# A change to a kernel

A Trainium2 kernel in Tile for eight cores. Each change is traced through the code before it is run; then its result is given, and at the end why.

## The inputs

From the reference program:

~~~python
D_MODEL = 1024
BATCH = 1
SEQ = 512
DEPTH = 2
N_MIXERS = 2
N_SSD = (DEPTH + 1) // 2
N_GMLP = DEPTH // 2
SSD_EXPAND = 2
SSD_INNER = SSD_EXPAND * D_MODEL
SSD_HEADDIM = 64
SSD_HEADS = SSD_INNER // SSD_HEADDIM
SSD_GROUPS = 8
SSD_STATE = 128
SSD_CONV_DIM = SSD_INNER + 2 * SSD_GROUPS * SSD_STATE
SSD_IN_DIM = 2 * SSD_INNER + 2 * SSD_GROUPS * SSD_STATE + SSD_HEADS
CONV_K = 4
CHUNK = 128
DT_MIN = 0.001
DT_MAX = 0.1
GMLP_INNER = 2 * D_MODEL
GMLP_GROUPS = 16
GMLP_GROUP_DIM = GMLP_INNER // GMLP_GROUPS
GMLP_CHUNK = 128
FFN_DIM = int(math.ceil((8 * D_MODEL / 3) / 256) * 256)
PLE_DIM = 256
RMS_EPS = 1e-6
LN_EPS = 1e-5
kernel_name = 'hybrid_ssd_gmlp_trunk'
_first_inputs = setup_float32
_narrow_inputs = setup_float32
~~~

The reference program's inputs, by name, type and shape, before any split over the cores:

~~~text
x: bfloat16 [1, 512, 1024]
p: bfloat16 [2, 1, 512, 256]
norm_mix: bfloat16 [2, 1024]
norm_ffn: bfloat16 [2, 1024]
ssd_w_in: bfloat16 [1, 1024, 6176]
ssd_conv_w: bfloat16 [1, 4, 4096]
ssd_conv_b: bfloat16 [1, 4096]
ssd_dt_bias: bfloat16 [1, 32]
ssd_a_log: bfloat16 [1, 32]
ssd_d: bfloat16 [1, 32]
ssd_norm_w: bfloat16 [1, 2048]
ssd_w_out: bfloat16 [1, 2048, 1024]
gmlp_w_in: bfloat16 [1, 1024, 4096]
gmlp_b_in: bfloat16 [1, 4096]
gmlp_ln_w: bfloat16 [1, 2048]
gmlp_ln_b: bfloat16 [1, 2048]
gmlp_w_s: bfloat16 [1, 16, 128, 128]
gmlp_b_s: bfloat16 [1, 16, 128]
gmlp_w_out: bfloat16 [1, 2048, 1024]
ffn_w_gate: bfloat16 [2, 1024, 2816]
ffn_w_up: bfloat16 [2, 1024, 2816]
ffn_w_down: bfloat16 [2, 2816, 1024]
ple_w_proj: bfloat16 [2, 256, 1024]
ple_norm: bfloat16 [2, 1024]
ple_gate_norm: bfloat16 [2, 1024]
ple_w_gate: bfloat16 [2, 1024, 1024]
final_norm: bfloat16 [1024]
~~~

## The kernel

This version passes the check below. Parts that the changes do not touch are left out, as marked.

~~~python
from concourse import mybir
import concourse.bass as bass
BF = mybir.dt.bfloat16
HF = mybir.dt.float16
F32 = mybir.dt.float32
ALU = mybir.AluOpType
ACT = mybir.ActivationFunctionType
AX = mybir.AxisListType
# ... lines 9 to 23 stand in the diff
            return 1200.0
        return 2400.0 if self.cols.get(k - 2, 0) < 3060 else 1950.0
    def span(self, ap):
        dims = ap.ap
        width = dims[0][0] or 1
        lo = ap.offset % width if isinstance(ap.offset, int) else 0
        return lo, lo + sum((n - 1) * st for st, n in dims[1:]) + 1
    def ready(self, ap):
        lo, hi = self.span(ap)
        w = self.writes.get(ap.name, {})
# ... lines 34 to 43 stand in the diff
                n *= 4
            dur = max(n / self.pe_rate(t), 0.026)
            k = int((t + 8.6) / 3.4133)
            self.cols[k] = self.cols.get(k, 0) + n
# ... lines 48 to 94 stand in the diff
    def __getattr__(self, op):
        f = getattr(self.real, op)
        def call(*a, **k):
            r = f(*a, **k)
            self.last = r
            if op in ("dma_start", "partition_id", "preload_act_table", "preload_act_table_set", "memset", "affine_select"):
                return r
            aps = [x for x in list(a) + [v for n, v in k.items() if n not in ("out", "accum_out")] if hasattr(x, "free_size")]
# ... lines 103 to 112 stand in the diff
    return {
        "ssd_dt_bias": (None, W8),
        "ssd_a_log": (None, W8),
# ... lines 116 to 127 left out
def kernel(tc, ins, outs):
    nc = tc.nc
    E = Steps()
    V, S, P, T = (Engine(E, r, e) for r, e in ((nc.vector, "DVE"), (nc.scalar, "ACT"), (nc.gpsimd, "POOL"), (nc.tensor, "PE")))
    out = outs[0]
    def dep(later, earlier):
# ... lines 134 to 139 left out
    with (
        tc.sbuf_pool(name="const", bufs=1) as cp,
        tc.sbuf_pool(name="common", bufs=3) as common,
        tc.psum_pool(name="ps", bufs=1) as ps,
    ):
        pools = [cp]
        late_cm = []
        tmp_cm = tc.sbuf_pool(name="tmp0", bufs=2)
        tmp0 = tmp_cm.__enter__()
        class wk:
            @staticmethod
            def tile(shape, dt, name):
                return (tmp0 if name in SSD_TILES else common if name in ROW_TILES else late_cm[1]).tile(shape, dt, name=name, bufs=BUFS.get(name, 2))
        early_cm = tc.sbuf_pool(name="early", bufs=1)
        ep = early_cm.__enter__()
        def ct(shape, dt=BF, name=None):
            return pools[-1].tile(shape, dt, name=name)
# ... lines 157 to 163 stand in the diff
        onesf = ct([128, 128], name="onesf")
        V.memset(onesf[:], 1.0)
        warm = ct([128, 256], name="warm")
        V.memset(warm[:], 0.0)
        ident = ct([128, 128], name="ident")
        P.affine_select(out=ident[:], in_=onesf[:], pattern=[[-1, 128]], compare_op=ALU.is_equal, fill=0.0, base=0, channel_multiplier=1)
        def D(out, in_):
# ... lines 171 to 173 left out
            E.move(out, None, n, 335e3 if run >= 512 else 180e3, 0.9, E.free["PE"] if E.live else 0.0)
# ... lines 175 to 180 left out
        S.dma_start(out=vr0[:], in_=r2(ins["norm_mix"][0:1, :]))
        S.dma_start(out=hv[:, 1, :], in_=ins["ssd_a_log"][0:1, :].to_broadcast((128, 4)))
        S.dma_start(out=hv[:, 0, :], in_=ins["ssd_dt_bias"][0:1, :].to_broadcast((128, 4)))
        S.preload_act_table_set("natural_log_exp_and_others")
# ... lines 185 to 203 left out
        D(out=hv[:, 2, :], in_=ins["ssd_d"][0:1, :].to_broadcast((128, 4)))
        wz = et([128, 8, 256], name="wz")
        D(out=wz[:], in_=w_in[:, bass.ds(pid * 256, 256)].rearrange("(k p) c -> p k c", p=128))
        wo = et([128, 2, 1024], name="wo")
        D(out=wo[:], in_=ins["ssd_w_out"][0].rearrange("(m p) c -> p m c", p=128))
# ... lines 209 to 221 left out
        P.affine_select(out=tri[:], in_=onesf[:], pattern=[[1, 128]], compare_op=ALU.is_ge, fill=0.0, base=0, channel_multiplier=-1)
        stri = ct([128, 128], name="stri")
        P.affine_select(out=stri[:], in_=onesf[:], pattern=[[-1, 128]], compare_op=ALU.is_gt, fill=0.0, base=0, channel_multiplier=1)
# ... lines 225 to 239 left out
        def load_ple(l):
            pp = ct([128, 2, 1024], name=f"wpp{l}")
# ... lines 242 to 257 left out
        a2a_d, ag_d, st_d, fin_d = {}, {}, {}, {}
# ... lines 259 to 271 left out
        with tc.collective(replica_groups=G, shared_outs=shared, sems=11 * NP) as cc:
            sems = list(cc.sems)
            def send(dst, src, **kw):
                sem = sems.pop(0)
                n = dst.partition_size() * dst.free_size() * (4 if str(dst.dtype).endswith("32") else 2)
                E.move(dst, src, n, 360e3, 0.45)
                inc = cc.remote_dma_broadcast_einops(dst, src, remote_sem=sem, **kw)
                cc.wait_inc(sem, inc, acquire=[dst])
# ... lines 280 to 282 left out
            def start_fillers():
                pw = pt([128, 256], F32, "t", "pt")
                def filler():
# ... lines 286 to 289 left out
            identh = ct([128, 128], HF, name="identh")
# ... lines 291 to 296 left out
            vec = ct([128, 68], F32, name="vec")
# ... lines 298 to 313 left out
            def x_stats(q):
                for j in (2 * q, 2 * q + 1):
                    sqx = wk.tile([128, 1024], BF, name="sqx")
# ... lines 317 to 331 left out
            def x_rsb(q):
                pb = pt([128, 256], F32, "s", "pss")
# ... lines 334 to 337 left out
            dD = et([128, 2, 128], HF, name="dD")
# ... lines 339 to 356 left out
            sm = ct([128, 4, 12], F32, name="sm")
# ... lines 358 to 372 left out
            def decay_da(v, na):
                V.scalar_tensor_tensor(dt[:], v[:], 0.0, na[:], ALU.max, ALU.add)
                V.tensor_tensor(dab[:], dt[:], bc4(aneg[:]), ALU.mult)
                pm = pt([128, 4, 12], F32, "s", "pss")
# ... lines 377 to 380 left out
            def decay_rh(j):
                rh = wk.tile([128, 4, 128], BF, name="rh")
                V.tensor_tensor(
                    rh[:],
                    tri[:].unsqueeze(1).to_broadcast((128, 4, 128)),
                    dab[:, j, :].unsqueeze(2).to_broadcast((128, 4, 128)),
                    ALU.mult,
                )
                return rh
            def decay_lm(j, rh):
                pl = pt([128, 512], F32, "s", "pss")
                T.matmul(pl[:], stri[:], rh[:], start=True, stop=True)
                S.activation(Lm[:, j, :], pl[:], ACT.Exp)
            def aneg_exp():
                S.activation(aneg[:], hv[:, 1, :], ACT.Exp)
            def aneg_neg():
                V.tensor_scalar(aneg[:], aneg[:], -1.0, None, ALU.mult)
            h = ct([128, 8, 64], F32, name="h")
            pT = ct([128, 4, 64], name="pT")
            def own_rows():
                px = pt([128, 8, 64], BF, "t", "pt")
                for o in range(8):
                    for j in range(4):
                        T.transpose(px[:, o, 16 * j : 16 * j + 16], xo[:, j, 128 * o : 128 * o + 128], ident[0:16, 0:16])
                V.tensor_copy(h[:], px[:])
                px = pt([128, 4, 64], BF, "t", "pt")
                for l in range(2):
                    for k in range(2):
                        for j in range(4):
                            T.transpose(px[:, 2 * l + k, 16 * j : 16 * j + 16], po[:, l, j, 128 * k : 128 * k + 128], ident[0:16, 0:16])
                V.tensor_copy(pT[:], px[:])
            xbc = et([128, 4, 512], HF, name="xbc")
            sz = et([128, 4, 256], F32, name="sz")
            yT = et([128, 2, 512], HF, name="yT")
            st = et([128, 4, 256], name="st")
            def in_xbc(q, c):
                t0, N = 256 * q, 256
                w = (wx[:, :, 0:128], wx[:, :, 128:256], wb[:], wc[:])[c]
                pp = pt([128, N])
                for k in range(8):
                    T.matmul(pp[:], w[:, k, :], hnT[:, k, t0 : t0 + N], start=k == 0, stop=k == 7)
                return pp
            def pre_evac(q, c, pp):
                V.tensor_tensor(pre[:, c, 3 + 256 * q : 259 + 256 * q], pp[:], rsb[:, 256 * q : 256 * q + 256], ALU.mult)
            def conv(q, c):
                t0, N = 256 * q, 256
                pp = pt([128, N])
                for t in range(4):
                    T.matmul(pp[:], dg[:, c, t, :], pre[:, c, t0 + t : t0 + t + N], start=t == 0, stop=t == 3)
                S.activation(xbc[:, c, t0 : t0 + N], pp[:], ACT.Silu, bias=vec1[:, 16 + c : 17 + c])
            def in_z(j):
                pp = pt([128, 256])
# ... lines 433 to 442 stand in the diff
                for c in range(3):
# ... lines 444 to 535 stand in the diff
                return sq
            def spread(rs, nt):
# ... lines 538 to 659 stand in the diff
                vv = wk.tile([128, 2, 256], F32, name="vv")
                bst = wk.tile([128, 2, 6], F32, name="bst")
                uu = wk.tile([128, 2, 256], BF, name="uu")
                def gather(jj):
# ... lines 664 to 698 stand in the diff
                agg = wk.tile([128, 2, 8, 6], F32, name="agg")
                V.tensor_copy(agg[:], st_d[q][:].rearrange("p r (j s) -> p j r s", s=6))
# ... lines 701 to 748 stand in the diff
            def front():
                x_stats(0)
                aneg_exp()
# ... lines 752 to 763 left out
                p0.append(in_xbc(0, 1))
# ... lines 765 to 767 left out
                p0.append(in_xbc(0, 2))
# ... lines 769 to 771 left out
                p0.append(in_xbc(0, 3))
# ... lines 773 to 779 left out
                S.preload_act_table(ACT.Silu)
                p1.append(in_xbc(1, 1))
                pre_evac(1, 0, p1[0])
                p1.append(in_xbc(1, 2))
                pre_evac(1, 1, p1[1])
# ... lines 785 to 824 stand in the diff
                yield from gmlp(q)
                yield from reduce_rows(2, q)
                yield from norm_send(2, q, nffn[1])
                yield from ffn(1, 2, 3, q)
                yield from reduce_rows(3, q)
                yield from ple(1, q)
                yield from final_rows(q)
            def switch():
                early_cm.__exit__(None, None, None)
                tmp_cm.__exit__(None, None, None)
                late_cm.append(tc.sbuf_pool(name="late", bufs=1, reuse_waits="tile"))
# ... lines 836 to 844 stand in the diff
                u = ct([128, 8, 352], name="wu1")
                d = ct([128, 3, 1024], name="wd1")
                pp = ct([128, 2, 1024], name="wpp1")
                pg = ct([128, 8, 1024], name="wpg1")
                gw.extend((wgi, wgo))
                wg.append(g), wu.append(u), wd.append(d), wpp.append(pp), wpg.append(pg)
                kp = lambda a: a.rearrange("(k p) c -> p k c", p=128)
                gin = ins["gmlp_w_in"][0]
                jobs = [
                    (wgi[:, :, 256:512], kp(gin[:, bass.ds(pid * 256 + 2048, 256)])),
                    (wgi[:, :, 0:256], kp(gin[:, bass.ds(pid * 256, 256)])),
                    (wgo[:], kp(ins["gmlp_w_out"][0])),
                    (pp[:], kp(ins["ple_w_proj"][1])),
                ]
                for t, n in ((g, "ffn_w_gate"), (u, "ffn_w_up")):
                    for i in range(2):
                        jobs.append((t[:, 4 * i : 4 * i + 4, :], kp(ins[n][1])[:, 4 * i : 4 * i + 4, :]))
                jobs.append((d[:, 0:2, :], kp(ins["ffn_w_down"][1][0:256, :])))
                jobs.append((d[0:96, 2, :], ins["ffn_w_down"][1][256:352, :]))
                for i in range(4):
                    jobs.append((pg[:, 2 * i : 2 * i + 2, :], kp(ins["ple_w_gate"][1])[:, 2 * i : 2 * i + 2, :]))
# ... lines 866 to 889 stand in the diff
            with tc.manual_schedule(engines={getattr(mybir.EngineType, e) for e in ("PE", "DVE", "Activation", "Pool", "SP")}):
                E.run()
            late_cm[0].__exit__(None, None, None)
~~~

## The check

Each version is built for the chip and then run in the instruction-level simulator with its race detector on. The run must end, and the outputs must be finite and agree with the reference within bounds. A version can fail by a data race, a semaphore race, a deadlock, NaN or inf, wrong values, a read of memory that it has not written, or a refusal by the build. The simulator fills memory that was never written with NaN and refuses most reads of bytes that still belong to an earlier tile. Tile gives a tile its slot at its first write; tiles of one tag take their slots in the order in which the code first writes them, while other ready work may be reordered; a deadlock over slots is found when the kernel is built.

## Change 1, to the kernel above

~~~diff
--- before.py
+++ after.py
@@ -9,15 +9,16 @@
 G = [list(range(8))]
 W8 = ("core_a", "core_b", "hbm")
 NP = 2
-BUFS = {"esq": 1, "ew": 1, "ot": 1, "rws": 1, "sqx": 1, "rwf": 1, "sg": 3, "g": 4, "gss": 4}
+BUFS = {"esq": 1, "ew": 1, "ot": 1, "rws": 1, "sqx": 1, "rwf": 1, "sg": 3, "g": 4, "gss": 4, "xd": 4, "wm": 4, "bt": 4, "xe": 3, "gs": 1}
 ROW_TILES = ("esq", "ew", "rws", "rwf", "a2s", "nsq", "nhw", "nrs", "hns")
 SSD_TILES = ("sqx", "rh", "dtv", "dtn", "cbm", "wm", "xd", "xe", "bt", "sd", "g", "y1", "gs", "gss", "gn")
-HOP = 0.12
+HOP = {"PE": 0.2, "DVE": 0.13, "ACT": 0.13, "POOL": 0.13}
 class Steps:
     def __init__(self):
         self.free = {"PE": 0.3, "DVE": 0.3, "ACT": 0.3, "POOL": 1.3, "DMA": 1.2}
         self.writes, self.live, self.done = {}, [], {}
-        self.end, self.cols, self.filler = 0.0, {}, None
+        self.end, self.cols, self.filler, self.cur = 0.0, {}, None, None
+        self.slots, self.held = {"a": [0.0] * 4, "t": [0.0] * 2, "s": [0.0] * 2}, {}
     def pe_rate(self, t):
         k = int((t + 8.6) / 3.4133)
         if self.cols.get(k - 1, 0) < 3060:
@@ -34,10 +35,9 @@
         if (lo, hi) in w:
             return w[lo, hi]
         return max((t for (a, b), t in w.items() if a < hi and b > lo), default=0.0)
-    def note(self, eng, op, outs, ins, dur=None, after=0.0):
+    def note(self, eng, op, outs, ins):
         n = outs[0].free_size()
-        dep = max([self.ready(a) for a in ins] + [0.0])
-        t = max(self.free[eng], dep + HOP if dep else 0.0, after)
+        t = max([self.free[eng]] + [self.ready(a) for a in ins])
         if eng == "PE":
             n = ins[-1].free_size() if op == "matmul" else n
             if str(ins[0].dtype).endswith("32"):
@@ -48,47 +48,68 @@
         elif eng == "DVE":
             dur = 0.07 + n * (0.00105 if op in ("tensor_tensor", "scalar_tensor_tensor", "tensor_copy") else 0.0008)
         elif eng == "ACT":
-            dur = 0.17 + n * 0.0007
-        elif eng == "POOL":
+            dur = 0.15 + n * 0.0007 + (0.1 if len(outs) > 1 else 0)
+        else:
             dur = 0.51 + 0.15 * (n - 1) if outs[0].ap[0][1] <= 128 and n <= 2 else 0.14 + n * 0.0017
         self.free[eng] = t + dur
-        self.end = max(self.end, t + dur)
+        done = t + dur + HOP[eng]
+        self.end = max(self.end, done)
         for o in outs:
-            self.writes.setdefault(o.name, {})[self.span(o)] = t + dur
+            self.writes.setdefault(o.name, {})[self.span(o)] = done
+        if eng != "PE":
+            for a in ins:
+                tag = self.held.pop(a.name, None)
+                if tag:
+                    self.slots[tag].append(done)
+    def alloc(self, tag, name):
+        if self.slots[tag]:
+            self.slots[tag].remove(min(self.slots[tag]))
+        self.held[name] = tag
     def move(self, dst, src, nbytes, rate, lat, after=0.0):
         t = max(self.free["DMA"], after)
         if src is not None:
-            t = max(t, self.ready(src) + 0.45)
+            t = max(t, self.ready(src) + 0.35)
+            self.free["POOL"] = max(self.free["POOL"], self.ready(src)) + 0.1
         self.free["DMA"] = t + nbytes / rate
         self.end = max(self.end, self.free["DMA"] + lat)
         self.writes.setdefault(dst.name, {})[self.span(dst)] = self.free["DMA"] + lat
-    def add(self, gen, prio):
-        self.live.append([gen, prio, self.free["PE"], None])
-    def fire(self, name, lat=0.0):
-        self.done[name] = self.end + HOP
+    def add(self, gen, prio, eng="PE", ready=0.0):
+        self.live.append([gen, prio, ready, eng, None])
+    def spawn(self, gen, eng, prio=-1):
+        self.add(gen, prio, eng, self.end)
+    def fire(self, name, at=None):
+        self.done[name] = self.end if at is None else at
+    def start(self, th):
+        t = max(th[2], self.free[th[3] if th[3] in self.free else "PE"])
+        if th[3] not in self.free:
+            for tag in th[3][2:]:
+                t = max(t, min(self.slots[tag], default=1e9))
+        return t
     def run(self):
         while self.live:
             for th in self.live:
-                if th[3] is not None and th[3] in self.done:
-                    th[2], th[3] = max(th[2], self.done[th[3]]), None
-            free = [th for th in self.live if th[3] is None]
-            now = max(self.free["PE"], min(th[2] for th in free))
-            th = min((th for th in free if th[2] <= now), key=lambda th: (th[1], th[2]))
-            if self.filler is not None and th[2] < 1e6:
-                while self.free["PE"] < th[2] - 0.35:
+                if th[4] is not None and th[4] in self.done:
+                    th[2], th[4] = max(th[2], self.done[th[4]]), None
+            cands = sorted(((self.start(th), th[1], i) for i, th in enumerate(self.live) if th[4] is None))
+            s, _, i = cands[0]
+            eng = self.live[i][3][:2]
+            same = [(p, t, i) for t, p, i in cands if t <= s + 0.02 and self.live[i][3][:2] == eng]
+            th = self.live[min(same)[2]]
+            if eng == "PE" and self.filler is not None:
+                while self.free["PE"] < s - 0.35:
                     self.filler()
-            self.end = th[2]
+            self.end, self.cur = s, th
             try:
                 r = next(th[0])
             except StopIteration:
                 self.live.remove(th)
                 continue
             if isinstance(r, str):
-                th[3] = r
-                continue
-            th[2] = self.end + HOP if r[1] else now
-            if len(r) > 2:
-                th[1] = r[2]
+                th[2], th[3] = self.end, r
+            elif isinstance(r[1], str):
+                th[2], th[3], th[4] = self.end, r[0], r[1]
+            else:
+                th[2], th[3] = s + r[1], r[0]
 class Engine:
     def __init__(self, steps, real, eng):
         self.steps, self.real, self.eng, self.last = steps, real, eng, None
@@ -103,10 +124,7 @@
             outs = [k[n] for n in ("out", "accum_out") if n in k]
             if "out" not in k:
                 outs, aps = [aps[0]] + outs, aps[1:]
-            if op == "bn_aggr" or op == "bn_stats":
-                self.steps.note(self.eng, op, outs, aps, after=self.steps.free[self.eng])
-            else:
-                self.steps.note(self.eng, op, outs, aps)
+            self.steps.note(self.eng, op, outs, aps)
             return r
         return call
 def input_shard_spec():
@@ -157,7 +175,9 @@
         def et(shape, dt=BF, name=None):
             return ep.tile(shape, dt, name=name)
         def pt(shape, dt=F32, tag="a", name="pa"):
-            return ps.tile(shape, dt, tag=tag, name=name, bufs={"a": 4, "t": 2, "s": 2}[tag])
+            t = ps.tile(shape, dt, tag=tag, name=name, bufs={"a": 4, "t": 2, "s": 2}[tag])
+            E.alloc(tag, t[:].name)
+            return t
         xr = et([128, 4, 1024], name="xr")
         xin = ins["x"][0].rearrange("(j p) d -> p j d", p=128)
         r2 = lambda a: a.rearrange("l (k c) -> (l k) c", c=128)
@@ -433,10 +453,29 @@
                 for k in range(8):
                     T.matmul(pp[:], hnT[:, k, 128 * j : 128 * j + 128], wz[:, k, :], start=k == 0, stop=k == 7)
                 S.activation(sz[:, j, :], pp[:], ACT.Silu, scale=rsx[:, j : j + 1])
+                E.fire(f"z{j}")
             hb = lambda a: a.unsqueeze(2).to_broadcast((128, 4, 64))
             h4 = lambda a: a.rearrange("p (h c) -> p h c", c=64)
             sds = {}
+            xes, bts = {}, {}
+            def state_chain():
+                for j in range(3):
+                    yield ("PEa", f"xe{j}")
+                    pst = pt([128, 256])
+                    T.matmul(pst[:], bts[j][:], xes[j][:], start=True, stop=True)
+                    if j == 0:
+                        yield "ACT"
+                        S.copy(st[:, 1, :], pst[:])
+                    else:
+                        yield "DVE"
+                        V.tensor_tensor(st[:, j + 1, :], sd[:], pst[:], ALU.add)
+                    E.fire(f"st{j + 1}")
+                    if j < 2:
+                        yield "POOL"
+                        sd = wk.tile([128, 256], F32, name="sd")
+                        P.tensor_tensor(h4(sd[:]), h4(st[:, j + 1, :]), hb(sm[:, j + 1, 8:12]), ALU.mult)
             def ssd_chunk(j):
+                yield ("PEts", f"conv{j // 2}")
                 cs = slice(128 * j, 128 * j + 128)
                 B, C = xbc[:, 2, cs], xbc[:, 3, cs]
                 ptk = pt([128, 384], HF, "t", "pt")
@@ -444,92 +483,96 @@
                     T.transpose(ptk[:, 128 * c : 128 * c + 128], xbc[:, c, cs], identh[:])
                 pcb = pt([128, 128], F32, "s", "pss")
                 T.matmul(pcb[:], B, C, start=True, stop=True)
+                yield "ACT"
+                bts[j] = bt = wk.tile([128, 128], BF, name="bt")
+                S.copy(bt[:], ptk[:, 256:384])
+                yield ("DVE", 0)
                 xd = wk.tile([128, 256], BF, name="xd")
                 V.tensor_tensor(h4(xd[:]), h4(ptk[:, 0:256]), hb(dt[:, j, :]), ALU.mult)
-                bt = wk.tile([128, 128], BF, name="bt")
-                S.copy(bt[:], ptk[:, 256:384])
                 cbm = wk.tile([128, 128], BF, name="cbm")
                 V.tensor_tensor(cbm[:], pcb[:], tri[:], ALU.mult)
+                yield ("POOL", 0.45)
+                if j < 3:
+                    xes[j] = xe = wk.tile([128, 256], BF, name="xe")
+                    P.tensor_tensor(h4(xe[:]), h4(xd[:]), hb(sm[:, j, 4:8]), ALU.mult)
+                    E.fire(f"xe{j}")
+                yield ("DVE", 0.2)
                 wm = wk.tile([128, 4, 128], BF, name="wm")
                 V.tensor_tensor(wm[:], Lm[:, j, :].rearrange("p (h l) -> p h l", l=128), cbm[:].unsqueeze(1).to_broadcast((128, 4, 128)), ALU.mult)
-                yield 0.3, 0.6
-                xe = wk.tile([128, 256], BF, name="xe")
-                P.tensor_tensor(h4(xe[:]), h4(xd[:]), hb(sm[:, j, 4:8]), ALU.mult)
-                yield 0, 0.8
+                yield ("PEa", f"st{j}") if j else "PEa"
+                py = pt([128, 2, 256])
+                for m in range(2):
+                    T.matmul(py[:, 0, 128 * m : 128 * m + 128], xbc[:, m, cs], dD[:, m, :], start=True, stop=False, skip_group_check=True)
+                    for hh in (2 * m, 2 * m + 1):
+                        T.matmul(py[:, 0, 64 * hh : 64 * hh + 64], wm[:, hh, :], xd[:, 64 * hh : 64 * hh + 64], start=False, stop=True, skip_group_check=True)
                 if j > 0:
-                    yield f"st{j}"
-                if j < 3:
-                    pst = pt([128, 256])
-                    T.matmul(pst[:], bt[:], xe[:], start=True, stop=True)
-                py = pt([128, 256])
-                for m in range(2):
-                    T.matmul(py[:, 128 * m : 128 * m + 128], xbc[:, m, cs], dD[:, m, :], start=True, stop=False, skip_group_check=True)
-                    for hh in (2 * m, 2 * m + 1):
-                        T.matmul(py[:, 64 * hh : 64 * hh + 64], wm[:, hh, :], xd[:, 64 * hh : 64 * hh + 64], start=False, stop=True, skip_group_check=True)
-                if j > 0:
-                    pyo = pt([128, 256])
-                    T.matmul(pyo[:], C, st[:, j, :], start=True, stop=True)
-                if j == 0:
-                    S.copy(st[:, 1, :], pst[:])
-                elif j < 3:
-                    V.tensor_tensor(st[:, j + 1, :], sds[j][:], pst[:], ALU.add)
+                    T.matmul(py[:, 1, :], C, st[:, j, :], start=True, stop=True, skip_group_check=True)
+                yield ("DVE", f"z{j}")
                 g = wk.tile([128, 256], F32, name="g")
                 if j > 0:
                     y1 = wk.tile([128, 256], F32, name="y1")
-                    V.tensor_tensor(h4(y1[:]), h4(pyo[:]), hb(sm[:, j, 0:4]), ALU.mult)
-                    V.tensor_tensor(y1[:], y1[:], py[:], ALU.add)
+                    V.tensor_tensor(h4(y1[:]), h4(py[:, 1, :]), hb(sm[:, j, 0:4]), ALU.mult)
+                    V.tensor_tensor(y1[:], y1[:], py[:, 0, :], ALU.add)
                     V.tensor_tensor(g[:], y1[:], sz[:, j, :], ALU.mult)
                 else:
-                    V.tensor_tensor(g[:], py[:], sz[:, j, :], ALU.mult)
-                yield 0.6, 0.6
-                if j < 2:
-                    sds[j + 1] = wk.tile([128, 256], F32, name="sd")
-                    P.tensor_tensor(h4(sds[j + 1][:]), h4(st[:, j + 1, :]), hb(sm[:, j + 1, 8:12]), ALU.mult)
-                E.fire(f"st{j + 1}", 0.3)
-                yield 0, 0.6
+                    V.tensor_tensor(g[:], py[:, 0, :], sz[:, j, :], ALU.mult)
+                yield "ACT"
                 gs = wk.tile([128, 256], BF, name="gs")
                 ss = wk.tile([128, 1], F32, name="gss")
                 S.activation(gs[:], g[:], ACT.Square, accum_out=ss[:])
-                yield 0, 0.7
+                yield "DVE"
                 V.tensor_scalar(ss[:], ss[:], 1.0 / 256, 1e-5, ALU.mult, ALU.add)
-                yield 0, 0.25
+                yield "POOL"
                 rsqrt(ss[:], ss[:])
-                yield 0, 0.7
+                yield "DVE"
                 gn = wk.tile([128, 256], HF, name="gn")
                 V.tensor_scalar(gn[:], g[:], ss[:], None, ALU.mult)
-                yield 0, 0.35
+                yield "PEt"
                 pg = pt([128, 2, 128], HF, "t", "pt")
                 for m in range(2):
                     T.transpose(pg[:, m, :], gn[:, 128 * m : 128 * m + 128], identh[:])
+                yield "ACT"
                 S.activation(yT[:, 0, cs], pg[:, 0, :], ACT.Copy, scale=vec1[:, 20:21])
+                yield ("DVE", 0)
                 V.tensor_scalar(yT[:, 1, cs], pg[:, 1, :], vec1[:, 21:22], None, ALU.mult)
-                yield 0.13, 0.6
-            def partial_send(s, q, rows, movs):
+                E.fire(f"y{j}")
+            def partial_send(s, q, rows, movs, prio):
                 src = wk.tile([128, 8, 8, 32], HF if s == 0 else BF, "a2s")
-                for o2 in range(4):
-                    pp = pt([128, 2, 256])
-                    for oo in range(2):
-                        o = 2 * o2 + oo
-                        for i, (w, mv) in enumerate(zip(rows, movs)):
-                            T.matmul(pp[:, oo, :], w[:, 128 * o : 128 * o + 128], mv, start=i == 0, stop=i == len(movs) - 1)
+                left = [4]
+                def evac(o2, pp):
                     dst = src[:, :, 2 * o2 : 2 * o2 + 2, :].rearrange("p s o t -> p o s t")
                     sv = pp[:].rearrange("p o (s t) -> p o s t", t=32)
                     if o2 % 2:
                         S.copy(dst, sv)
                     else:
                         V.tensor_copy(dst, sv)
-                    yield 0.265 * len(movs), 0.7 if o2 == 3 else 0
+                    left[0] -= 1
+                    if not left[0]:
+                        E.fire(f"a2s{s}{q}")
+                    return
+                    yield
+                for o2 in range(4):
+                    if o2:
+                        yield ("PEa", 0)
+                    pp = pt([128, 2, 256])
+                    for oo in range(2):
+                        o = 2 * o2 + oo
+                        for i, (w, mv) in enumerate(zip(rows, movs)):
+                            T.matmul(pp[:, oo, :], w[:, 128 * o : 128 * o + 128], mv, start=i == 0, stop=i == len(movs) - 1)
+                    E.spawn(evac(o2, pp), "ACT" if o2 % 2 else "DVE")
+                yield ("POOL", f"a2s{s}{q}")
                 send(a2a_d[s, q][:], src[:].rearrange("p s o t -> p s (o t)"), rearrange="R p S f -> S p R f")
-                yield 0, 3.0, q / 10
+                E.cur[1] = prio
             def rows_of(q):
                 return h[:, :, 32 * q : 32 * q + 32]
             def reduce_rows(s, q):
+                yield "PEa"
                 pp = pt([128, 8, 32])
                 for r in range(8):
                     T.matmul(pp[:].rearrange("p o t -> p (o t)"), ident[:], a2a_d[s, q][:, r, :], start=r == 0, stop=r == 7)
+                yield "DVE"
                 hr = rows_of(q)
                 V.tensor_tensor(hr, hr, pp[:], ALU.add)
-                yield 1.05, 0.6
             def square_rows(q):
                 sq = wk.tile([128, 8, 32], BF, name="nsq")
                 S.activation(sq[:], rows_of(q), ACT.Square)
@@ -538,122 +581,140 @@
                 pb = pt([128, nt], F32, "s", "pss")
                 T.matmul(pb[:], rs[:].to_broadcast((nt, 128)), identf[0:nt, 0:nt], start=True, stop=True)
                 return pb
-            def norm_rs(q, nt=32, sq=None, up=1.0):
-                if sq is None:
-                    sq = square_rows(q)
-                    yield 0, 0.5
+            def norm_rs(nt, sq, up=1.0):
+                yield "PEs"
                 pn = pt([nt, 1], F32, "s", "pss")
                 for o in range(8):
                     T.matmul(pn[:], sq[:, o, :], onesf[:, 0:1], start=o == 0, stop=o == 7)
+                yield "DVE"
                 rs = wk.tile([nt, 1], F32, name="nrs")
                 V.tensor_scalar(rs[:], pn[:], 1.0 / 1024 / up**2, 1e-6 / up**2, ALU.mult, ALU.add)
-                yield 0.2, 0.4
+                yield "POOL"
                 rsqrt(rs[:], rs[:])
-                yield 0, 0.7
                 return rs
             def norm_send(s, q, w):
+                yield "POOL"
                 hr = rows_of(q)
                 hw = wk.tile([128, 8, 32], F32, name="nhw")
                 P.tensor_tensor(hw[:], hr, w.unsqueeze(2).to_broadcast((128, 8, 32)), ALU.mult)
-                rs = yield from norm_rs(q)
+                yield ("ACT", 0)
+                sq = square_rows(q)
+                rs = yield from norm_rs(32, sq)
+                yield "PEs"
                 pb = spread(rs, 32)
+                yield "DVE"
                 hn = wk.tile([128, 8, 32], HF, name="hns")
                 V.tensor_tensor(hn[:], hw[:], pb[:].unsqueeze(1).to_broadcast((128, 8, 32)), ALU.mult)
-                yield 0.1, 0.5
+                yield "POOL"
                 send(ag_d[s, q][:].rearrange("p r o t -> p r (o t)"), hn[:].rearrange("p o t -> p (o t)"), repeat="R p f -> S p R f")
-                yield 0, 2.7, 2 + s + q / 10
+                E.cur[1] = 2 + s + q / 10
             def ffn(l, s_in, s_out, q):
                 d = ag_d[s_in, q]
                 mid = wk.tile([128, 3, 256], BF, name="mid")
+                def gate(t, M, pgu):
+                    sg = wk.tile([128, 256], F32, name="sg")
+                    S.activation(sg[:M, :], pgu[:M, 0, :], ACT.Silu)
+                    yield ("DVE", f"up{l}{q}{t}")
+                    V.tensor_tensor(mid[:M, t, :], sg[:M, :], pgu[:M, 1, :], ALU.mult)
+                    E.fire(f"mid{l}{q}{t}")
                 for t in range(3):
                     M = 128 if t < 2 else 96
+                    yield "PEa" if t == 0 else ("PEa", 0)
                     pgu = pt([128, 2, 256])
                     for i, w in enumerate((wg[l], wu[l])):
+                        if i:
+                            yield ("PE", 0)
                         for k in range(8):
                             T.matmul(pgu[:M, i, :], w[:, k, 128 * t : 128 * t + M], d[:, :, k, :], start=k == 0, stop=k == 7)
                         if i == 0:
-                            yield 1.05, 0
-                    sg = wk.tile([128, 256], F32, name="sg")
-                    S.activation(sg[:M, :], pgu[:M, 0, :], ACT.Silu)
-                    V.tensor_tensor(mid[:M, t, :], sg[:M, :], pgu[:M, 1, :], ALU.mult)
-                    yield 1.05, t == 2
+                            E.spawn(gate(t, M, pgu), "ACT")
+                        else:
+                            E.fire(f"up{l}{q}{t}")
                 rows = [wd[l][:, 0, :], wd[l][:, 1, :], wd[l][0:96, 2, :]]
                 movs = [mid[:, 0, :], mid[:, 1, :], mid[0:96, 2, :]]
-                yield from partial_send(s_out, q, rows, movs)
+                yield ("PEa", f"mid{l}{q}2")
+                yield from partial_send(s_out, q, rows, movs, q / 10)
             eh = ct([128, 2, 8, 64], F32, name="eh")
             def ple_embed(l):
                 pe = pt([128, 8, 64])
                 for o in range(8):
                     for k in range(2):
                         T.matmul(pe[:, o, :], wpp[l][:, k, 128 * o : 128 * o + 128], pT[:, 2 * l + k, :], start=k == 0, stop=k == 1)
+                yield "ACT"
                 sq = wk.tile([128, 8, 64], BF, name="esq")
                 S.activation(sq[:], pe[:], ACT.Square)
+                yield ("DVE", 0.6)
                 ew = wk.tile([128, 8, 64], F32, name="ew")
                 V.scalar_tensor_tensor(ew[:], pe[:], 0.5, nple[l].unsqueeze(2).to_broadcast((128, 8, 64)), ALU.mult, ALU.mult)
-                yield 0.55, 1.0
-                rs = yield from norm_rs(0, 64, sq)
+                rs = yield from norm_rs(64, sq)
+                yield "PEs"
                 pb = spread(rs, 64)
+                yield "DVE"
                 V.tensor_tensor(eh[:, l, :, :], ew[:], pb[:].unsqueeze(1).to_broadcast((128, 8, 64)), ALU.mult)
-                yield 0.1, 0
+                E.fire(f"embed{l}")
             def ple(l, q):
                 hr = rows_of(q)
                 e = eh[:, l, :, 32 * q : 32 * q + 32]
+                yield ("DVE", f"embed{l}")
                 hg = wk.tile([128, 8, 32], HF, name="hg")
                 V.scalar_tensor_tensor(hg[:], hr, 1.0 / 16, nplg[l].unsqueeze(2).to_broadcast((128, 8, 32)), ALU.mult, ALU.mult)
-                sq = square_rows(q)
-                yield 0, 0.45
+                base = wk.tile([128, 8, 32], F32, name="pbase")
+                rb = wk.tile([128, 32], F32, name="prb")
+                def side():
+                    sq = square_rows(q)
+                    rs = yield from norm_rs(32, sq)
+                    yield "PEs"
+                    pb = spread(rs, 32)
+                    yield "DVE"
+                    V.tensor_copy(rb[:], pb[:])
+                    E.fire(f"rb{l}{q}")
+                    yield "POOL"
+                    P.tensor_tensor(base[:], hr, e, ALU.add)
+                    E.fire(f"base{l}{q}")
+                E.add(side(), q / 10 - 0.05, "ACT", E.cur[2])
+                yield "PEa"
                 pp = pt([128, 8, 32])
                 for o in range(8):
                     for k in range(8):
                         T.matmul(pp[:, o, :], wpg[l][:, k, 128 * o : 128 * o + 128], hg[:, k, :], start=k == 0, stop=k == 7)
-                    if o == 0:
-                        pn = norm_rs(q, 32, sq)
-                        next(pn)
                     if o == 3:
-                        next(pn)
-                        base = wk.tile([128, 8, 32], F32, name="pbase")
-                        P.tensor_tensor(base[:], hr, e, ALU.add)
-                try:
-                    next(pn)
-                except StopIteration as r:
-                    rs = r.value
-                yield 1.8, 0
-                pb = spread(rs, 32)
-                rb = wk.tile([128, 32], F32, name="prb")
-                V.tensor_copy(rb[:], pb[:])
+                        yield ("PE", 0)
+                yield ("DVE", f"rb{l}{q}")
                 th = wk.tile([128, 8, 32], F32, name="pth")
                 V.tensor_tensor(th[:], pp[:], rb[:].unsqueeze(1).to_broadcast((128, 8, 32)), ALU.mult)
-                yield 0, 0.6
+                yield "ACT"
                 S.activation(th[:], th[:], ACT.Tanh, scale=8.0)
-                yield 0, 0.4
+                yield ("DVE", f"base{l}{q}")
                 V.tensor_tensor(th[:], th[:], e, ALU.mult)
                 V.tensor_tensor(hr, base[:], th[:], ALU.add)
-                yield 0, 0.5
             wsT = ct([128, 2, 128], name="wsT")
             Cg = ct([128, 2, 128], F32, name="Cg")
             def gmlp_setup():
+                yield "PEt"
                 pw = pt([128, 2, 128], BF, "t", "pt")
                 for g in range(2):
                     T.transpose(pw[:, g, :], wsn[:, g, :], ident[:])
+                yield "DVE"
                 V.tensor_tensor(wsT[:], pw[:], tri[:].unsqueeze(1).to_broadcast((128, 2, 128)), ALU.mult)
-                yield 0.15, 0.8
+                yield "PEs"
                 prs = pt([128, 2, 128], F32, "s", "pss")
                 for g in range(2):
                     T.matmul(prs[0:1, g, :], onesf[:, 0:1], wsT[:, g, :], start=True, stop=True)
+                yield "DVE"
                 rws = wk.tile([1, 2, 2, 128], BF, name="rws")
                 rwf = wk.tile([1, 2, 128], F32, name="rwf")
                 V.tensor_copy(rwf[:], prs[0:1, :, :])
                 V.tensor_copy(rws[:, 0, :, :], rwf[:])
                 V.tensor_tensor(rws[:, 1, :, :], rwf[:], rws[:, 0, :, :], ALU.subtract)
-                yield 0.15, 1.2
+                yield "PEs"
                 pc = pt([128, 2, 128], F32, "s", "pss")
                 for g in range(2):
                     gs = slice(128 * g, 128 * g + 128)
                     T.matmul(pc[:, g, :], lnbr[:, gs], rws[:, 0, g, :], start=True, stop=False)
                     T.matmul(pc[:, g, :], lnbr[:, gs], rws[:, 1, g, :], start=False, stop=False)
                     T.matmul(pc[:, g, :], onesf[0:1, :], bsr[:, g, :], start=False, stop=True)
+                yield "DVE"
                 V.tensor_copy(Cg[:], pc[:])
-                yield 0.4, 0
             def gmlp(q):
                 d = ag_d[1, q]
                 wgi, wgo = gw
@@ -664,35 +725,49 @@
                     dc = wk.tile([128, 8, 128], HF, name="dc")
                     V.tensor_copy(dc[:].rearrange("p k (r i) -> p k r i", i=16), d[:, :, :, 16 * jj : 16 * jj + 16].rearrange("p r k i -> p k r i"))
                     return dc
+                left = [2]
+                def v_tail(jj, pp):
+                    S.activation(vv[:, jj, :], pp[:], ACT.Gelu)
+                    yield "DVE"
+                    V.bn_stats(bst[:, jj, :], vv[:, jj, :])
+                    left[0] -= 1
+                    if not left[0]:
+                        yield "POOL"
+                        send(st_d[q][:], bst[:].rearrange("p j s -> p (j s)"), repeat="R p f -> S p R f")
+                        E.fire(f"stats{q}")
                 def v_part(jj, dc):
                     pp = pt([128, 256])
                     for k in range(8):
                         T.matmul(pp[:], dc[:, k, :], wgi[:, k, 256:512], start=k == 0, stop=False)
                     T.matmul(pp[:], onesf[0:1, :], bvv[:], start=False, stop=True)
-                    S.activation(vv[:, jj, :], pp[:], ACT.Gelu)
-                    V.bn_stats(bst[:, jj, :], vv[:, jj, :])
-                def u_part(g):
-                    pu = pt([128, 256])
-                    for k in range(8):
-                        T.matmul(pu[:], wgi[:, k, 128 * g : 128 * g + 128], d[:, :, k, :], start=k == 0, stop=k == 7)
+                    E.spawn(v_tail(jj, pp), "ACT")
+                def u_tail(g, pu):
                     S.activation(
                         uu[:, g, :].rearrange("p (j r i) -> p r j i", j=2, i=16),
                         pu[:].rearrange("p (r j i) -> p r j i", j=2, i=16),
                         ACT.Gelu,
                         bias=vec[:, 64 + g : 65 + g],
                     )
-                dc = gather(0)
+                    E.fire(f"uu{q}{g}")
+                    return
+                    yield
+                def u_part(g):
+                    pu = pt([128, 256])
+                    for k in range(8):
+                        T.matmul(pu[:], wgi[:, k, 128 * g : 128 * g + 128], d[:, :, k, :], start=k == 0, stop=k == 7)
+                    E.spawn(u_tail(g, pu), "ACT")
+                yield "DVE"
+                dcs = [gather(0), gather(1)]
+                yield ("PEa", 0)
                 u_part(0)
-                yield 1.05, 0
-                v_part(0, dc)
-                dc = gather(1)
-                yield 1.2, 0
-                v_part(1, dc)
-                yield 1.2, 0
+                yield ("PEa", 0.3)
+                v_part(0, dcs[0])
+                yield ("PEa", 0.3)
+                v_part(1, dcs[1])
+                yield ("PEa", 0)
                 u_part(1)
-                yield 1.05, 0, q / 10
-                send(st_d[q][:], bst[:].rearrange("p j s -> p (j s)"), repeat="R p f -> S p R f")
-                yield 0, 2.2
+                E.cur[1] = q / 10
+                yield ("DVE", f"stats{q}")
                 mv = wk.tile([128, 2, 2], F32, name="mv")
                 rs = wk.tile([128, 2], F32, name="lrs")
                 vn = wk.tile([128, 2, 256], BF, name="vn")
@@ -701,48 +776,56 @@
                 for jj in range(2):
                     V.bn_aggr(mv[:, jj, :], agg[:, jj, :, :].rearrange("p r s -> p (r s)"))
                 V.tensor_scalar(rs[:], mv[:, :, 1], 1e-5, None, ALU.add)
-                yield 0, 0.9
+                yield "POOL"
                 rsqrt(rs[:], rs[:])
-                yield 0, 0.8
+                yield "DVE"
                 for jj in range(2):
                     V.tensor_scalar(vn[:, jj, :], vv[:, jj, :], mv[:, jj, 0:1], rs[:, jj : jj + 1], ALU.subtract, ALU.mult)
-                yield 0, 0.7
                 gm = wk.tile([128, 2, 256], BF, name="gm")
+                left2 = [2]
+                def m_tail(g, pm):
+                    m1 = wk.tile([128, 2, 128], F32, name="m1")
+                    V.scalar_tensor_tensor(m1[:], pm[:], vec[:, 66 + g : 67 + g], Cg[:, g, :].unsqueeze(1).to_broadcast((128, 2, 128)), ALU.mult, ALU.add)
+                    yield ("DVE", f"uu{q}{g}")
+                    V.tensor_tensor(gm[:, g, :], m1[:].rearrange("p j t -> p (j t)"), uu[:, g, :], ALU.mult)
+                    left2[0] -= 1
+                    if not left2[0]:
+                        E.fire(f"gm{q}")
                 for g in range(2):
+                    yield "PEa" if g == 0 else ("PEa", 0)
                     pm = pt([128, 2, 128])
                     for jj in range(2):
                         T.matmul(pm[:, jj, :], vn[:, jj, 128 * g : 128 * g + 128], wsT[:, g, :], start=True, stop=True)
-                    m1 = wk.tile([128, 2, 128], F32, name="m1")
-                    V.scalar_tensor_tensor(m1[:], pm[:], vec[:, 66 + g : 67 + g], Cg[:, g, :].unsqueeze(1).to_broadcast((128, 2, 128)), ALU.mult, ALU.add)
-                    V.tensor_tensor(gm[:, g, :], m1[:].rearrange("p j t -> p (j t)"), uu[:, g, :], ALU.mult)
-                yield 0.28, 1.6
+                    E.spawn(m_tail(g, pm), "DVE")
+                yield ("PEa", f"gm{q}")
                 movs = [gm[:, g, :].rearrange("p (j r i) -> p r j i", j=2, i=16) for g in range(2)]
-                yield from partial_send(2, q, [wgo[:, g, :] for g in range(2)], movs)
+                yield from partial_send(2, q, [wgo[:, g, :] for g in range(2)], movs, q / 10)
             def final_rows(q):
                 hr = rows_of(q)
+                yield "DVE"
                 hw = wk.tile([128, 8, 32], HF, name="hg")
                 V.scalar_tensor_tensor(hw[:], hr, 1.0 / 64, nfin.unsqueeze(2).to_broadcast((128, 8, 32)), ALU.mult, ALU.mult)
+                pf = []
+                def turn():
+                    for i in range(2):
+                        if i:
+                            yield ("PEa", 0)
+                        pf.append(pt([32, 512]))
+                        for o in range(4):
+                            T.matmul(pf[i][:, 128 * o : 128 * o + 128], hw[:, 4 * i + o, :], identh[:], start=True, stop=True)
+                    E.fire(f"pf{q}")
+                E.spawn(turn(), "PEa", q / 10)
+                yield ("ACT", 0)
                 sq = square_rows(q)
-                yield 0, 0.5
-                pn = norm_rs(q, 32, sq, 64.0)
-                next(pn)
-                pf = [pt([32, 512]) for _ in range(2)]
-                for i in range(2):
-                    for o in range(4):
-                        T.matmul(pf[i][:, 128 * o : 128 * o + 128], hw[:, 4 * i + o, :], identh[:], start=True, stop=True)
-                next(pn)
-                try:
-                    next(pn)
-                except StopIteration as r:
-                    rs = r.value
-                yield 0.6, 0.9
+                rs = yield from norm_rs(32, sq, 64.0)
+                yield ("DVE", f"pf{q}")
                 ot = wk.tile([32, 1024], BF, name="ot")
                 V.tensor_scalar(ot[:, 0:512], pf[0][:], rs[:], None, ALU.mult)
+                yield ("ACT", 0)
                 S.activation(ot[:, 512:1024], pf[1][:], ACT.Copy, scale=rs[:])
-                yield 0, 0.8
+                yield "POOL"
                 for j in range(2):
                     send(fin_d[q, j], ot[16 * j : 16 * j + 16, :], repeat="R p f -> S (R p) f")
-                yield 0, 2.0
                 for j in range(2):
                     c = 2 * q + j
                     D(out=out[0, 128 * c : 128 * c + 128, :], in_=fin_d[q, j])
@@ -785,40 +868,34 @@
                 for c in (2, 3, 0, 1):
                     conv(0, c)
                 E.fire("conv0")
+                yield "PE"
                 p1.append(in_xbc(1, 3))
                 pre_evac(1, 2, p1[2])
                 pre_evac(1, 3, p1[3])
-                yield 0, 0
-                in_z(0)
-                yield 0, 0
-                in_z(1)
-                yield 0, 0
+                for j in range(2):
+                    yield ("PEa", 0)
+                    in_z(j)
                 for c in (2, 3, 0, 1):
+                    yield ("PEa", 0)
                     conv(1, c)
-                    yield 0, 0
                 E.fire("conv1")
                 for j in (2, 3):
+                    yield ("PEa", 0)
                     in_z(j)
-                    yield 0, 0
             left = [0, 1]
-            def chunk_thread(j):
-                yield f"conv{j // 2}"
-                yield from ssd_chunk(j)
-                E.fire(f"y{j}")
             def part(q):
-                for j in range(2):
-                    yield f"y{2 * q + j}"
+                yield ("PE", f"y{2 * q}")
+                yield ("PEa", f"y{2 * q + 1}")
                 movs = [yT[:, m, 256 * q : 256 * q + 256].rearrange("p (j r i) -> p r j i", j=2, i=16) for m in range(2)]
-                yield from partial_send(0, q, [wo[:, m, :] for m in range(2)], movs)
+                yield from partial_send(0, q, [wo[:, m, :] for m in range(2)], movs, q / 10)
                 left.remove(q)
                 if not left:
                     switch()
-                yield "own"
+                yield ("PE", "own")
                 yield from reduce_rows(0, q)
                 yield from norm_send(0, q, nffn[0])
-                yield "late"
+                yield ("PE", "late")
                 yield from ffn(0, 0, 1, q)
-                yield "embed0"
                 yield from reduce_rows(1, q)
                 yield from ple(0, q)
                 yield from norm_send(1, q, nmix[1])
@@ -836,9 +913,8 @@
                 pools.append(late_cm[0].__enter__())
                 late_cm.append(pools[-1])
                 E.fire("late")
-                E.add(load_thread(), -2)
+                E.add(load_thread(), -2, "PE", E.end)
             def load_thread():
-                yield 0, 0
                 wgi = ct([128, 8, 512], name="wgi")
                 wgo = ct([128, 2, 1024], name="wgo")
                 g = ct([128, 8, 352], name="wg1")
@@ -866,24 +942,24 @@
                 for n, (dst, src) in enumerate(jobs):
                     dep(D(out=dst, in_=src), T.last)
                     if n == 3:
-                        E.fire("wpp1")
-                    yield 0, 2.6
+                        E.fire("wpp1", E.free["DMA"] + 1)
+                    yield ("PE", 2.6)
             def embed_thread():
-                yield "y1"
+                yield ("PEt", "y1")
                 vecs(vec, vr2)
+                yield ("PEt", 0)
                 own_rows()
-                yield 1.2, 0
-                E.fire("own", 0.4)
-                yield "y3"
+                E.fire("own")
+                yield ("PEa", "y3")
                 start_fillers()
                 yield from ple_embed(0)
-                E.fire("embed0")
                 yield from gmlp_setup()
-                yield "wpp1"
+                yield ("PEa", "wpp1")
                 yield from ple_embed(1)
             E.add(front(), 8)
+            E.add(state_chain(), 0.9)
             for j in range(4):
-                E.add(chunk_thread(j), 1 + j / 10)
+                E.add(ssd_chunk(j), 1 + j / 10)
             for q in range(NP):
                 E.add(part(q), 1 + q / 10)
             E.add(embed_thread(), 2.5)
~~~

### Trace

1. Hunks in order.
 - BUFS adds xd, wm, bt at 4, xe at 3, gs at 1. HOP becomes a dict. Steps gains `slots` and `held`.
 - note, move, add, fire, run: the planner picks by start time, engine and tag.
 - `pt` calls `E.alloc`.
 - The SSD chunk is split from `state_chain`; py becomes [128,2,256], absorbing pyo.
 - partial_send, gate, v_tail, u_tail and m_tail are spawned generators.
 - norm gets engine names; ple, gmlp and final get event names too. front yields between conv0 and `p1.append(in_xbc(1, 3))`.
 - load_thread steps every 2.6; embed_thread yields are renamed.

2. Planner mechanics. A yield is a string, (engine, event) or (engine, delay), and the three branches in `run` match these. `th[3][2:]` of "PEts" gives tags t and s; "PEa" gives a. "POOL" and "ACT" are keys of `free`, so they are not parsed as tags. `yield ("PEa", f"st{j}") if j else "PEa"` yields the whole conditional. `E.add(load_thread(), -2, "PE", E.end)` matches `add(gen, prio, eng, ready)`. No malformed yield is visible.

3. Is every awaited event fired? z0..z3 come from in_z; xe0..xe2 from chunks 0 to 2; st1..st3 from state_chain; y0..y3 from chunk ends; a2s from the fourth evac; mid from gate; conv0, conv1, up, stats, uu, gm, rb, base, pf, embed and wpp1 are all fired in the diff. "own" and "late" too. state_chain waits on xe2 and produces st3, which chunk 3 takes; no event loop forms.

4. Is each producer emitted before its reader? Down-projection waits only for `mid..2`. The gates for t=0,1,2 share priority -1 and engines; gate 0's DVE step is ready earlier, and on a tie the tuple `(p, t, i)` takes the lower index. So mid 0 and 1 precede mid 2. The send waits for `left[0]` to reach 0, so all four a2s evacuations precede it. vn reads vv after stats, which needs both v_tails. gm counts both m_tails, each after its uu.

5. wsT and Cg have no event. gmlp_setup follows embed0, with six short steps; ple(0) waits embed0 and then runs matmuls, a norm, a gather and the gmlp v and u parts before pm. The setup comes well ahead under the planner's times. Weight jobs: 14 steps of 2.6, so wgi is emitted by step 2, wgo at step 3, wd1 by about 26 and wpg1 by about 36 after the switch. Two feed-forward blocks and a gmlp stand before wpg1's reader, so emission order is plausibly kept.

6. State arithmetic. Old: st[j+1] = sds[j] + pst, with sds[j+1] = st[j+1]·sm[j+1,8:12]. New: after j=0, sd = st[1]·sm[1]; j=1 adds pst1; sd = st[2]·sm[2]; j=2 adds pst2. Identical. py's off-diagonal term still waits for st{j}.

7. py accumulation. The tile is 2·256·4 = 2048 bytes, one bank. For m=0 the dD matmul starts columns 0:128, and two start=False matmuls add on set bits. m=1 starts 128:256, clearing the bank's bits but not its data, as the Trainium skill's PSUM page says. m=0 is already complete by then. The C matmul starts 256:512 last, after both groups closed. Sums stay right.

8. Is pgu a collision? Silu on pgu[:,0] may now be emitted between the gate and up matmuls of the same bank. PE then writes the bank ACT reads. Tile serialises a same-bank pair of two engines within one tensor, so this becomes a wait, not a race. Up waits for Silu; Silu waits on one of three sg slots, freed by multiplies whose up matmul is normally earlier on PE. The same serialisation covers ple's pp halves, which are read only after both.

9. Slot deadlock, tag a, four slots. At front's new `yield "PE"`, p1[2] is written but not evacuated. Other threads may then run chunks 0 and 1. Worst case: p1[2], py0 and py1 (waiting z0, z1) hold three; pst0 and pst1 pass through the fourth, with evacuations that need nothing from front. in_xbc(1,3) takes the fourth, pre_evac frees two, and in_z(0) follows. Chunks 2 and 3 cannot enter, since conv1 is later. Later py2 and py3 hold two while in_z(2), in_z(3) need one. No cycle.

10. Half-finished holders later: the model returns a pgu slot after Silu although the multiply still reads it. At most one such tile exists per q, so two of four; the rest drain without them. final_rows takes two per q, four in all, released once rs exists, which uses tag s only. That closes as well.

11. Tag t, two slots: ptk is read by ACT then DVE, and xd's `("DVE", 0)` is ready at the ACT start, before the modelled slot return. pg of chunk 0 needs gn, hence xd0, so ptk0 is already free. start_fillers keeps one slot permanently; gmlp_setup uses the other. If unseen warm-up code also held a t tile without a reader, the model would reach `default=1e9` and spin in `filler`; those lines are left out, so this cannot be decided.

12. SBUF tags of two: cbm has two slots and DVE both writes and reads it. A third cbm ahead of wm0 would block DVE on itself. Chunks 0 and 1 write cbm; wm0 is due about 0.65 later, while chunk 2 waits for conv1, behind two in_z and four convs. So wm0 precedes cbm2. xd, wm, bt and xe now have a slot per use; gs on ACT alone with one slot is read by nobody. nrs has three possible users (two q and the embed), each briefly held; coincidence of all three with a DVE-to-PE dependence inside is possible but not shown.

13. Pools. tmp0 grows by two xd (1024 B), two wm (2048), two bt (512) and one xe (512), less one gs (512): about 3.5 KiB. The total cannot be formed. `switch()` runs after both partial_sends, hence after y0..y3, so every chunk and state step has been emitted. own_rows waits y1 and has the intervening work to be emitted in; the pool of xo and po is not printed.

14. Operands: Pool touches only SBUF (xe, sd, base, hw); PSUM reads sit on ACT or DVE. Each DVE op has one PSUM tensor input: y1 reads py[:,1], then py[:,0], in separate instructions.

15. Weighing. No certain fault appears. The riskiest new access is ACT's Silu on half a bank while PE goes on to the other half, closed by Tile's bank tracking. Next is p1[2] held across the new yield, closed by `pre_evac(1, 2, p1[2])` with one slot still free. The remaining risk is a slot cycle from the new order. The forecast is a pass.

Verdict before the run: it passes the check (chance of passing: 66 in 100).

### Result

The version deadlocked.

~~~text
concourse.bass_interp.DeadlockException: Deadlock detected!
Tile cbm_650 (needed by I-651, InstTensorTensor from kernel.py::119) is waiting for a slot of tag 'cbm' (without tag= or offset=, a tile's tag is its name) of pool 'tmp0' (bufs=2); all of that tag's slots are held by cbm_622, cbm_635.
If the tiles on a line above must be live at the same time, raise bufs= for their tag or give some of them another tag.
Core 0, ins I-653, InstTensorScalarPtr from kernel.py::119 deadlocked waiting for instruction I-651, InstTensorTensor from kernel.py::119 to start in instruction I-653
Core 0, ins I-659, InstTensorTensor from kernel.py::119 deadlocked waiting for instruction I-653, InstTensorScalarPtr from kernel.py::119 to start in instruction I-659
Core 0, ins I-667, InstMatmult from kernel.py::119 deadlocked waiting for instruction
~~~

## Trying a fix

I-651, the DVE multiply that writes a third `cbm`, waits for one of two slots held by cbm_622 and cbm_635. I-653 and I-659 stand behind it. The change splits a chunk between `cbm` and its only reader, the `wm` multiply: `yield ("POOL", 0.45)` and `yield ("DVE", 0.2)` let other chunks write theirs first. Both operations run on DVE, so a third write ahead of the readers that free the slots can never start. Step 12 names this block but excludes it by the planner's times; nothing enforces them, and chunks 2 and 3 both start at `conv1`. Four chunks write `cbm` once each, so four slots remove the wait under any interleaving, as for `xd` and `wm`. `m_tail` has the same slip: it writes `m1`, then yields before reading it on DVE. Waiting first costs no space.

~~~diff
--- before.py
+++ after.py
@@ -10,5 +10,5 @@
 W8 = ("core_a", "core_b", "hbm")
 NP = 2
-BUFS = {"esq": 1, "ew": 1, "ot": 1, "rws": 1, "sqx": 1, "rwf": 1, "sg": 3, "g": 4, "gss": 4, "xd": 4, "wm": 4, "bt": 4, "xe": 3, "gs": 1}
+BUFS = {"esq": 1, "ew": 1, "ot": 1, "rws": 1, "sqx": 1, "rwf": 1, "sg": 3, "g": 4, "gss": 4, "xd": 4, "wm": 4, "bt": 4, "cbm": 4, "xe": 3, "gs": 1}
 ROW_TILES = ("esq", "ew", "rws", "rwf", "a2s", "nsq", "nhw", "nrs", "hns")
 SSD_TILES = ("sqx", "rh", "dtv", "dtn", "cbm", "wm", "xd", "xe", "bt", "sd", "g", "y1", "gs", "gss", "gn")
@@ -785,7 +785,7 @@
                 left2 = [2]
                 def m_tail(g, pm):
+                    yield ("DVE", f"uu{q}{g}")
                     m1 = wk.tile([128, 2, 128], F32, name="m1")
                     V.scalar_tensor_tensor(m1[:], pm[:], vec[:, 66 + g : 67 + g], Cg[:, g, :].unsqueeze(1).to_broadcast((128, 2, 128)), ALU.mult, ALU.add)
-                    yield ("DVE", f"uu{q}{g}")
                     V.tensor_tensor(gm[:, g, :], m1[:].rearrange("p j t -> p (j t)"), uu[:, g, :], ALU.mult)
                     left2[0] -= 1
~~~

Each of the four `cbm` writes gets its own slot, so DVE cannot block on that tag. Two further slots of 128 bf16 values add 512 bytes per partition to `tmp0`, whose total cannot be formed from the printed lines. `m1` is now written and read in one step; `pm` waits only for an ACT step that needs nothing of it. The main risk is a second slot cycle hidden behind the first, over `gn`, `nrs`, `dc` or the PSUM tags, in the new order. Chance of passing: 66 in 100.

The patched version passed the check.

The run confirms that four `cbm` slots end the deadlock and still fit in `tmp0`; the patched version was not run on a chip. The patch cures the fault for the check and gives up 512 bytes per partition and no part of the change. The `m_tail` hunk was not tested alone and is not proven necessary. `gn`, with two slots for four chunks and its readers behind `yield "PEt"`, is another place to check; the run did not block there.

## Why change 1 failed

The rule: under `tc.manual_schedule` an engine keeps the emitted order, so a write that needs a slot still held must not stand ahead of the reader, on the same engine, that frees it, nor ahead of work on the same engine for which a reader on another engine waits. The planner does not see this limit for SBUF: `E.alloc` models PSUM tags only, and `cbm`, absent from BUFS, falls to `BUFS.get(name, 2)`. Before the change, `cbm` and `wm` stood in one block with no yield between them.

On a chip. The build stops while the instructions are being ordered, so no program exists and nothing reaches a chip.

The trace in hindsight. Step 12 went wrong. It saw the mechanism, "A third cbm ahead of wm0 would block DVE on itself", then closed it with "So wm0 precedes cbm2". It considered only `wm0` and took the delays 0.45 and 0.2 as an order. They are only earliest starts: `run` chooses by `start`, which includes `free["POOL"]` and `free["DVE"]`, and no event ties `wm` to a later chunk's `cbm`. `xe` on Pool, by `0.14 + n * 0.0017` with n=256, is planned at about 0.58 and can be queued behind other Pool work. Any two pending `wm` suffice, for instance those of chunks 1 and 2 before chunk 3.

The diff showed the clue: BUFS gains `xd`, `wm`, `bt` and `xe`, each matched to its number of uses, while `cbm` is left out. The slots of `gn` and `m1` were not counted either; step 11 names `gn` only for an order.

Step 15 left a slot cycle as the remaining risk and forecast a pass, because steps 9 to 11 had counted only PSUM tags and step 12 had wrongly cleared `cbm`. Step 1 also lists `partial_send` among the spawned generators; only its `evac` is spawned, which has no part in this fault.

To carry over. When a change inserts yields between a tile's write and its last read under a hand-ordered schedule, compare the number of threads that can sit between them with that tag's `bufs`; planned delays do not replace an event.
